# One modulated transformer layer with softmax attention, gated linear attention and FFN

A Trainium2 kernel in Tile, and a series of changes to it. Each change is traced through the code, then its result is given.

The kernel normalises and modulates 256 latent and 256 context tokens, projects them, runs gated linear attention and softmax attention, merges both and applies the feed-forward part. TensorE multiplies operands split into a high and a low part (`split`, `wsplit`), and ScalarE and VectorE do the splits, the evacuations and the elementwise work. The opening walks the 16 row tiles of `D` in groups, with `mod_both` producing the scale and shift of the next group while the current one is projected. PSUM is shared between the `acc` banks of the projections, one `main` bank and three `side` banks; most large SBUF tiles share the tag `M`. Data and slot dependencies are tracked from the accesses to each tile, and `in_order`, `pin`, `opening` and `chain` add edges that fix an order of issue.

## The inputs

The reference program's inputs, by name, type and shape:

~~~text
x: float32 [1, 256, 2048]
c: float32 [1, 2048]
ctx: float32 [1, 256, 2048]
c_ctx: float32 [2048]
w_mod: float32 [1, 2048, 12288]
b_mod: float32 [1, 12288]
g_mix: float32 [1, 2048]
w_in: float32 [1, 2048, 13344]
q_norm: float32 [1, 128]
k_norm: float32 [1, 128]
attn_sink: float32 [1, 16]
w_gate_f: float32 [1, 16, 1024]
b_gate_f: float32 [1, 1024]
w_gate_b: float32 [1, 16, 1024]
b_gate_b: float32 [1, 1024]
gla_norm: float32 [1, 512]
w_attn_o: float32 [1, 2048, 2048]
w_gla_o: float32 [1, 2048, 2048]
w_out: float32 [1, 2048, 2048]
g_ffn: float32 [1, 2048]
w_up: float32 [1, 2048, 11264]
conv_w: float32 [1, 3, 11264]
conv_b: float32 [1, 11264]
w_down: float32 [1, 5632, 2048]
~~~

## The kernel

This version passes the check below. Parts that the changes do not touch are left out, as marked.

~~~python
from contextlib import ExitStack
import numpy as np
import concourse.bass as bass
import concourse.tile as tile
from concourse import mybir
F32 = mybir.dt.float32
F32R = mybir.dt.float32r
U8 = mybir.dt.uint8
AF = mybir.ActivationFunctionType
ALU = mybir.AluOpType
AX = mybir.AxisListType
PSUM = bass.MemoryType.PSUM
P = 128
D = 2048
T = 256
KT = D // P
HD = 128
GRID_W = 64
EPS = 1e-6
NEG = -3.0e38
QA, KA, VA, QB, KB, VB, RB = 0, 2048, 2560, 3072, 4096, 5120, 7168
LR, GA, GB = 9216, 9248, 11296
DFF = 5632
SCALE = HD ** -0.5
def layer_kernel(ctx, tc, A, out):
    nc = tc.nc
    V, S, G, PE = nc.vector, nc.scalar, nc.gpsimd, nc.tensor
    pool = lambda *a, **k: ctx.enter_context(tc.tile_pool(*a, **k))
# ... lines 29 to 40 left out
    def M(name, shape, dt=F32):
        return big.tile(shape, dt, name=name, tag="M")
    def W2(tag, name, shape, dt=F32):
        return f2.tile(shape, dt, name=name, tag=tag, bufs=F2_BUFS[tag])
    def bank(name, shape=(P, 512), side=False):
        return ps.tile(list(shape), F32, name=name, tag="side" if side else "main", bufs=3 if side else 1)
    def split(hi, lo, src):
        S.activation(hi, src, AF.Copy)
        return V.tensor_tensor(lo, src, hi.bitcast(F32), op=ALU.subtract).ins
    def in_order(*ins):
        for a, b in zip(ins, ins[1:]):
            tc.add_manual_dep(b, a.name, mybir.DependencyInfo(
                mybir.DependencyClass.NoSync, mybir.DependencyReason.DATA), reason="order")
    last, pin = [None], [None]
    opening = []
    def pe_seq(i):
        if opening and opening[0] is not i.ins:
            in_order(opening[0], i.ins)
            opening[:] = [i.ins]
        return i
    def mm(*a, **k):
        r = pe_seq(PE.matmul(*a, **k))
        last[0] = r.ins
        return r
    def after(i):
        if pin[0] is not None:
            tc.add_manual_dep(i.ins, pin[0].name, mybir.DependencyInfo(
                mybir.DependencyClass.NoSync, mybir.DependencyReason.DATA), reason="place among the products")
        return i
    def mm_b(*a, **k):
        return pe_seq(after(PE.matmul(*a, **k)))
    def turn_b(*a):
        return pe_seq(after(PE.transpose(*a)))
    chain = [None]
    def load(dst, src):
        d = nc.sync.dma_start(dst, src).ins
        if chain and chain[-1] is None:
            chain[:] = [d]
        elif chain:
            tc.add_manual_dep(d, chain[-1].name, mybir.DependencyInfo(
                mybir.DependencyClass.NoSync, mybir.DependencyReason.DATA), reason="order of loads")
            chain[:] = [d]
        return d
    ident = cst.tile([P, P], F32, name="ident")
# ... lines 85 to 87 left out
    crow = sm.tile([32, P], F32, name="crow", tag="t128", bufs=2)
    nc.scalar.dma_start(crow[0:16, :], A["c"][0].rearrange("(k p) -> k p", p=P))
    nc.scalar.dma_start(crow[16:32, :], A["c_ctx"].rearrange("(k p) -> k p", p=P))
    sel = cst.tile([P, 34], F32, name="sel")
    G.dma_start(sel, A["k_sel"])
    ones = cst.tile([P, P], F32, name="ones")
# ... lines 94 to 99 left out
    csd = dram.tile([KT, P], F32, name="csd")
# ... lines 101 to 105 left out
    def columns(name, parts, eng=G, put=None):
        rows = sm.tile([P, P], F32, name="rows", tag="t128", bufs=2)
        n = 0
        for ap in parts:
            k = ap.shape[0] // P
            eng.dma_start(rows[n:n + k, :], ap.rearrange("(k p) -> k p", p=P))
            n += k
        t = cst.tile([P, n], F32, name=name)
        def turn():
            pt = bank("pt_" + name, (P, P))
            turn_b(pt[:, :n], rows[:n, :], ident[:n, :n])
            V.tensor_copy(t, pt[:, :n])
        if put is None:
            turn()
        else:
            put(turn)
        return t
# ... lines 123 to 129 left out
    def defer(n, fn):
        later.append([n, fn])
    def flush():
        while later:
            later.pop(0)[1]()
    def aside():
        if beside:
            beside[2] += beside[1]
            while beside[2] >= 1.0:
                beside[2] -= 1.0
                next(beside[0], None)
    def midway():
        if beside:
            pin[0] = last[0]
            aside()
            pin[0] = None
# ... lines 146 to 159 left out
    def wload(src):
        n = src.shape[0] // P
        raw = wr.tile([P, 2, 512], F32, name="raw", tag="raw")
        load(raw[:, 0:n, :], src.rearrange("(c p) d -> p c d", p=P))
        return raw
    hold, last_lo = [], [None]
    early, hold_hi = [], []
    def wsplit(src):
        if early and isinstance(early[0], tuple):
            return early.pop(0)
        return wsplit_raw(early.pop(0) if early else wload(src), src.shape[0] // P)
    def wsplit_raw(raw, n=2):
        with tc.high_priority():
            hi = wh.tile([P, 2, 512], F32R, name="whi", tag="whi")
            lo = wh.tile([P, 2, 512], F32R, name="wlo", tag="wlo")
            j = S.activation(hi[:, 0:n, :], raw[:, 0:n, :], AF.Copy).ins
            i = V.tensor_tensor(lo[:, 0:n, :], raw[:, 0:n, :], hi[:, 0:n, :].bitcast(F32), op=ALU.subtract).ins
            before = hold.pop(0) if hold else None
            if before is not None:
                in_order(before, i)
            before = hold_hi.pop(0) if hold_hi else None
            if before is not None:
                in_order(before, j)
            last_lo[0] = i
        return hi, lo
    def proj_nat(w, r0, c0, kts, lhs, evac, by_tile=False, mid=None):
        banks = [acc.tile([P, 512], F32, name="acc", tag="acc") for _ in lhs]
        mms = []
        for k0 in kts[::2]:
            tick()
            nk = min(2, kts[-1] + 1 - k0)
            hi, lo = wsplit(w[r0 + k0 * P:r0 + (k0 + nk) * P, c0:c0 + 512])
            def part0(i):
                for k in range(nk):
                    kt = k0 + k
                    ahi, alo = lhs[i](kt)
                    mm(banks[i], ahi, hi[:, k, :], start=(kt == kts[0]), stop=False)
                    mms.append(mm(banks[i], alo, hi[:, k, :], start=False, stop=False).ins)
            def part1(i):
                for k in range(nk):
                    kt = k0 + k
                    mms.append(mm(banks[i], lhs[i](kt)[0], lo[:, k, :], start=False,
                                         stop=(kt == kts[-1])).ins)
            if by_tile and k0 + nk > kts[-1]:
                for i in range(len(lhs)):
                    part0(i)
                    part1(i)
                    if i:
                        in_order(end, mms[-4])
                    end = mms[-1]
            else:
                for part in (part0, part1):
                    for i in range(len(lhs)):
                        part(i)
                    if part is part0:
                        (mid or midway)()
        for i in range(len(lhs)):
            evac(i, banks[i])
    def proj_T(w, c0, kts, rhs, evac, mid=None):
        n = len(rhs)
        per = 2 // n
        banks = [acc.tile([P, 512], F32, name="acc", tag="acc") for _ in range(4 // per)]
        for k0 in kts[::2]:
            tick()
            nk = min(2, kts[-1] + 1 - k0)
            hi, lo = wsplit(w[k0 * P:(k0 + nk) * P, c0:c0 + 512])
            for part in range(2):
                if part:
                    (mid or midway)()
                for f in range(4):
                    for k in range(nk):
                        kt = k0 + k
                        w_ = (lo if part else hi)[:, k, f * P:(f + 1) * P]
                        for i, r in enumerate(rhs):
                            b = (f % per) if n == 1 else i
                            o = banks[f // per][:, b * T:(b + 1) * T]
                            ahi, alo = r(kt)
                            mm(o, w_, ahi, start=(kt == kts[0] and b == 0 and part == 0),
                                      stop=(kt == kts[-1] and part == 1), skip_group_check=True)
                            if part == 0:
                                mm(o, w_, alo, start=False, stop=False, skip_group_check=True)
        for i in range(len(banks)):
            evac(i, banks[i])
    def proj_pair(w, c0, kts, pair, banks, evac):
        for k0 in kts[::2]:
            tick()
# ... lines 246 to 251 left out
            for f in range(4):
                for k in range(nk):
                    mm(banks[f][:, 0:T], lo[:, k, f * P:(f + 1) * P], pair(k0 + k)[:, 0, :],
                              start=False, stop=(k0 + k == kts[-1]), skip_group_check=True)
        for f in range(4):
            evac(f, banks[f])
    ALL = list(range(KT))
    def mod_both(part, t0, n, dst, put=None):
        a = []
        c0, w = part * D + t0 * P, n * P
        nk = 16 // n
        def step(k0):
            if k0 == 0:
                a.append(bank(f"pm{part}_{t0}", (P, w), side=True))
            raw = M("mraw", [P, nk, w])
            load(raw, w_mod[k0 * P:(k0 + nk) * P, c0:c0 + w].rearrange("(c p) d -> p c d", p=P))
            for k in range(nk):
                kt = k0 + k
                q = 32 * (kt % 4)
                mm_b(a[0][q:q + 32, :], cS[:, kt, :], raw[:, k, :], start=(kt < 4), stop=(kt >= 12))
            if k0 == KT - nk:
                tr = W2("fb", "mtr", [P, n, 4, 32])
                V.transpose(tr.rearrange("p a b c -> p (a b c)"), a[0])
                a.append(tr)
                if put is not None:
                    put(end)
        def end():
            pc = bank(f"pcol{part}_{t0}", (32, n * 4, 2))
            mm_b(pc, sel[:, 0:32], a[1].rearrange("p a b c -> p (a b) c")[:, :, 0:2], start=True, stop=True)
            pv = pc.rearrange("p (a b) c -> p b c a", b=4)
            for b4 in range(4):
                V.tensor_copy(dst[32 * b4:32 * b4 + 32, :, t0:t0 + n], pv[:, b4, :, :])
            b0 = part * 16 + t0
            d = dst[:, :, t0:t0 + n]
            V.tensor_tensor(d, d, bmod[:, b0:b0 + n].unsqueeze(1).to_broadcast([P, 2, n]), op=ALU.add)
        steps = [lambda k0=k0: step(k0) for k0 in range(0, KT, nk)]
        return steps if put is not None else steps + [end]
    def mod_latent(parts, begin=None):
        seq = [(part, dst, h, j) for h in range(2) for part, dst in parts for j in range(KT)]
        raws, row = {}, []
        def get(i):
            if 0 <= i < len(seq) and i not in raws:
                part, _, h, j = seq[i]
                raws[i] = wr.tile([P, 2, 512], F32, name="raw", tag="raw").rearrange("p a b -> p (a b)")
                load(raws[i], A["w_modT"][part - 2, h, j])
        def half(h):
            row[:] = [f2.tile([P, 1024], F32, name="csrow", tag="mod", bufs=1)]
            load(row[0], csd[8 * h:8 * h + 8, :].rearrange("k p -> (k p)").partition_broadcast(P))
        def step(i):
            part, dst, h, j = seq[i]
            get(i)
            get(i + 1)
            d = dst[:, j:j + 1]
            b0 = part * 16 + j
            i0 = V.tensor_tensor_reduce(out=raws[i], in0=raws[i], in1=row[0], scale=1.0,
                                        scalar=d if h else bmod[:, b0:b0 + 1],
                                        op0=ALU.mult, op1=ALU.add, accum_out=d).ins
            if begin is not None and i == 0:
                in_order(begin, i0)
            in_order(last_lo[0], i0)
        n = len(seq) // 2
        idle_ = lambda: None
        return ([lambda: half(0), idle_] + [lambda i=i: step(i) for i in range(n)]
                + [lambda: half(1), idle_] + [lambda i=i: step(i) for i in range(n, 2 * n)])
    def rows_from_cols(name, col):
        pt = bank("pt_" + name, (KT, P), side=True)
        turn_b(pt, col, ident)
        row = sm.tile([KT, P], F32, name="row", tag="t128", bufs=2)
        S.activation(row, pt, AF.Copy)
        d = dram.tile([KT, P], F32, name="d" + name)
        G.dma_start(d, row)
        r = M(name, [P, D])
        G.dma_start(r, d.rearrange("k p -> (k p)").partition_broadcast(P))
        return r
    shift1 = cst.tile([P, 2, KT], F32, name="shift1")
    scale1 = cst.tile([P, 2, KT], F32, name="scale1")
    shift2 = cst.tile([P, KT], F32, name="shift2")
    scale2 = cst.tile([P, KT], F32, name="scale2")
    gcol1 = cst.tile([P, KT], F32, name="gcol1")
    gcol2 = cst.tile([P, KT], F32, name="gcol2")
    def rms_scale(ss, n, shape):
        v = sm.tile(shape, F32, name="msq", tag="msq")
        r = sm.tile(shape, F32, name="rstd", tag="rstd")
        t = sm.tile(shape, F32, name="newt", tag="newt")
        V.tensor_scalar(v, ss, 1.0 / n, EPS, op0=ALU.mult, op1=ALU.add)
        S.activation(r, v, AF.Ln)
        S.activation(r, r, AF.Exp, scale=-0.5)
        V.tensor_tensor(t, r, r, op=ALU.mult)
        V.tensor_tensor(t, t, v, op=ALU.mult)
        V.tensor_scalar(t, t, -0.5, 1.5, op0=ALU.mult, op1=ALU.add)
        V.tensor_tensor(r, r, t, op=ALU.mult)
        return r
# ... lines 344 to 350 left out
    def load_tokens(s):
        x = []
        for t in range(2):
            x_ = x00
            if s or t:
                x_ = M(f"x{s}{t}", [P, D])
                load(x_, A["ctx" if s else "x"][0][t * P:(t + 1) * P, :])
            x.append(x_)
        return x
    def square(eng, x_, t, ss):
        junk = (kbt, vb0)[t].rearrange("p a b -> p (a b)")
        if eng is S:
            return S.activation(junk, x_, AF.Square, accum_out=ss[:, t:t + 1]).ins
        return V.scalar_tensor_tensor(junk, x_, 1.0, x_, op0=ALU.mult, op1=ALU.mult,
                                      accum_out=ss[:, t:t + 1]).ins
# ... lines 366 to 380 left out
    def factors(ss):
        cols = rms_scale(ss, D, [P, 2])
        dgs = [sm.tile([P, P], F32, name="dg", tag="t128", bufs=2) for _ in range(2)]
        for t in range(2):
            V.tensor_scalar(dgs[t], ident, cols[:, t:t + 1], None, op0=ALU.mult)
        return dgs
    def factor_row(s, dgs):
        pr = bank("pr", (P, T), side=True)
        for t in range(2):
            pe_seq(PE.matmul(pr[:, t * P:(t + 1) * P], ones[:, 0:P], dgs[t], start=True, stop=True))
        r = W2("fa", f"rrow{s}", [P, T])
        S.activation(r, pr, AF.Copy)
        rrow1.append(r)
    def h_tok(s, t):
        return lambda kt: (hh[s][kt // 8][:, kt % 8, t * P:(t + 1) * P],
                           hl[s][kt // 8][:, kt % 8, t * P:(t + 1) * P])
    def h_all(s):
        return lambda kt: (hh[s][kt // 8][:, kt % 8, :], hl[s][kt // 8][:, kt % 8, :])
    h_x = [h_tok(0, 0), h_tok(0, 1)]
    h_xc = h_x + [h_tok(1, 0), h_tok(1, 1)]
    def affine_split(hi, lo, xk, row, scale, shift):
        a = V.scalar_tensor_tensor(xk, xk, scale, row, op0=ALU.mult, op1=ALU.mult)
        S.activation(hi, xk, AF.Identity, bias=shift)
        b = V.scalar_tensor_tensor(lo, xk, shift, hi.bitcast(F32), op0=ALU.add, op1=ALU.subtract)
        return a.ins, b.ins
    def affine_scale(s, t0, n):
        sc = scale1[:, s, t0:t0 + n]
        V.scalar_tensor_tensor(sc, sc, 1.0, gmix[:, t0:t0 + n], op0=ALU.add, op1=ALU.mult)
        for kt in range(t0, t0 + n):
            xk = xr[2 * s + kt // 8][:, kt % 8, :]
            V.scalar_tensor_tensor(xk, xk, scale1[:, s, kt:kt + 1], rrow1[s], op0=ALU.mult, op1=ALU.mult)
    def affine_shift(s, t0, n):
        for kt in range(t0, t0 + n):
            xk = xr[2 * s + kt // 8][:, kt % 8, :]
            sh = shift1[:, s, kt:kt + 1]
            hi, lo = hh[s][kt // 8][:, kt % 8, :], hl[s][kt // 8][:, kt % 8, :]
            j = S.activation(hi, xk, AF.Identity, bias=sh).ins
            i = V.scalar_tensor_tensor(lo, xk, sh, hi.bitcast(F32), op0=ALU.add, op1=ALU.subtract).ins
        return i, j
    def add_to(dst, first):
        def evac(i, b):
            if first:
                S.activation(dst(i), b, AF.Copy)
            else:
                V.tensor_tensor(dst(i), dst(i), b, op=ALU.add)
        return evac
    hh, hl = [[], []], [[], []]
    def more_h(half):
        for s in range(2):
            hh[s].append(M(f"h{s}{half}hi", [P, 8, T], F32R))
            hl[s].append(M(f"h{s}{half}lo", [P, 8, T], F32R))
    warm = acc.tile([P, 512], F32, name="warm", tag="acc")
    def idle(n):
        for _ in range(n):
            pe_seq(PE.transpose(warm[:, 0:P], ident, ident))
    x_t = load_tokens(0)
    sums = [sm.tile([P, 2], F32, name="ss0", tag="ss0", bufs=2) for _ in range(2)]
# ... lines 438 to 440 left out
    turn_tokens(0, 1, x_t[1])
    turn_c1[0]()
    (a0, a1, ea), (b0, b1, eb) = mods[0]
    a0()
# ... lines 445 to 453 left out
    idle(6)
    eb()
    idle(14)
    more_h(0)
    qb0 = [W2("fc", "qb0", [P, 512]) for _ in range(4)]
    kts = ALL[0:2]
    early.extend(wload(w_in[0:2 * P, QB + j * 512:QB + j * 512 + 512]) for j in range(2))
    x_t = load_tokens(1)
    raws = [wload(w_in[0:2 * P, c:c + 512]) for c in (KB, VB)]
    i, j = affine_shift(0, *groups[0])
    hold.append(i)
    hold_hi.extend([None, j])
    proj_T(w_in, QB, kts, [h_all(0)], add_to(lambda i: qb0[i], True))
    sq0 = square(S, x_t[0], 0, sums[1])
    sq1 = square(V, x_t[1], 1, sums[1])
    proj_T(w_in, QB + 512, kts, [h_all(0)], add_to(lambda i: qb0[2 + i], True))
    in_order(last_lo[0], sq1)
    hold_hi.append(sq0)
    hold.append(sq1)
# ... lines 473 to 483 left out
    def mid_k():
        ea()
        b0()
        for s in range(2):
            affine_scale(s, *groups[1])
    def mid_v():
        eb()
        hi.append(affine_shift(0, *groups[1])[1])
    def evac_v(i, b):
        if i < 2:
            V.tensor_copy(vb0[:, i, :], b)
        else:
            in_order(hi[0], S.activation(vb0[:, i, :], b, AF.Copy).ins)
    hi = []
    proj_T(w_in, KB, kts, [h_all(0), h_all(1)], add_to(lambda i: kbt[:, i, :], True), mid=mid_k)
    b1()
    early.extend(wload(w_in[2 * P:4 * P, c:c + 512]) for c in (QB, QB + 512, KB, VB))
    proj_nat(w_in, 0, VB, kts, h_xc, evac_v, mid=mid_v)
    affine_shift(1, *groups[1])
    for gi, (t0, n) in enumerate(groups):
        if gi == 0:
            continue
        kts = ALL[t0:t0 + n]
        flush()
        while bg_steps:
            bg_steps.pop(0)()
        flush()
        if gi + 1 < len(groups):
            bg_steps.extend(mods[gi + 1][0] + mods[gi + 1][1])
            ticks = 4 * ((n + 1) // 2)
            bg_rate[:] = [(1.4 if gi > 1 else 1.0) * len(bg_steps) / ticks + 0.01, 0.0]
        if t0 == 8:
            more_h(1)
        for s in range(2):
            if gi > 1:
                affine_scale(s, t0, n)
                affine_shift(s, t0, n)
            if s == 0:
                for j in range(2):
                    proj_T(w_in, QB + j * 512, kts, [h_all(0)], add_to(lambda i, j=j: qb0[2 * j + i], False))
        proj_T(w_in, KB, kts, [h_all(0), h_all(1)], add_to(lambda i: kbt[:, i, :], False))
        proj_nat(w_in, 0, VB, kts, h_xc, add_to(lambda i: vb0[:, i, :], False), mid=flush if gi == 1 else None)
        opening.clear()
    chain.clear()
    cw0 = columns("cw0", [A["conv_w"][0, 0], A["b_gate_f"][0], A["b_gate_b"][0]])
    nbg = cw0[:, 88:104]
    V.tensor_scalar(nbg, nbg, -1.0, None, op0=ALU.mult)
    lmask = cst.tile([P, 7, P], U8, name="lmask")
    lm = M("lm", [P, 7, P])
    G.dma_start(lm, A["k_lmask"])
    V.tensor_copy(lmask, lm)
    wtm = M("wtm", [P, 1024])
    for j in range(4):
        G.dma_start(wtm[32 * j:32 * j + 16, :], A["w_gate_f"][0])
        G.dma_start(wtm[32 * j + 16:32 * j + 32, :], A["w_gate_b"][0])
    wgl = M("wgl", [P, 2048], F32R)
    wg = wgl[:, 0:1024]
    lr = wgl[:, 1024:2048].rearrange("p (d t) -> p d t", d=2)
    S.activation(wg, wtm, AF.Copy)
    V.tensor_tensor(wg[64:P, :], wtm[64:P, :], wg[64:P, :].bitcast(F32), op=ALU.subtract)
    wlr = W2("fb", "wlr", [P, KT, 32])
    G.dma_start(wlr, w_in[:, LR:LR + 32].rearrange("(k p) d -> p k d", p=P))
    pl = bank("plr")
    for k4 in range(4):
        for s in range(2):
            for part in (hh, hl):
                for k in range(4):
                    kt = 4 * k4 + k
                    PE.matmul(pl[32 * k:32 * k + 32, s * T:(s + 1) * T], wlr[:, kt, :],
                              part[s][kt // 8][:, kt % 8, :].bitcast(F32),
                              start=(k4 == 0 and s == 0 and part is hh),
                              stop=(k4 == 3 and part is hl), skip_group_check=True)
    lrp = W2("fb", "lrp", [P, 512])
    S.activation(lrp, pl, AF.Copy)
    pl = bank("plr2")
    for j in range(4):
        PE.matmul(pl[32 * j:32 * j + 32, :], sel[:, 0:32], lrp, start=True, stop=True)
    for d in range(2):
        mk = sel[:, 32 + d:33 + d]
        S.activation(lr[:, d, :], pl, AF.Identity, scale=mk)
        for q in (32, 96):
            r = lr[q:q + 32, d, :]
            V.scalar_tensor_tensor(r, pl[q:q + 32, :], mk[q:q + 32, :], r.bitcast(F32),
                                   op0=ALU.mult, op1=ALU.subtract)
    ssg = sm.tile([P, 4, 2], F32, name="ssg", bufs=1)
    og = []
    def q_evac(half):
        def eq(i, b):
            S.activation(qbt[:, half * 4 + 2 * i:half * 4 + 2 * i + 2, :],
                         b.rearrange("p (f t) -> p f t", f=2), AF.Copy, scale=1.0 / 16)
        return eq
    def gla_A(h, kb, qb, res):
        k_ = kb[:, (h % 2) * 2:(h % 2) * 2 + 2, 0:T]
        kc = kb[:, (h % 2) * 2:(h % 2) * 2 + 2, T:2 * T]
        q_ = qb[:, 2 * h:2 * h + 2, :]
        R = M("segs", [P, 4, 2, T])
        PF, SB, SX, PX = (R[:, i] for i in range(4))
# ... lines 581 to 599 left out
        at = sm.tile([P, 2, P], F32, name="at", tag="at", bufs=1)
# ... lines 601 to 606 left out
        def halves(x, m):
            v = x.rearrange("p d (n two h) -> p (d n) two h", two=2, h=m)
            return v[:, :, 0, :], v[:, :, 1, :]
        def products(lv, q2, k2):
            pa = bank("pa", (P, 2, P), side=True)
            for t in range(2):
                tq = t if lv < 7 else 1 - t
                for dt in range(2):
                    mm_b(pa[:, t, :], k2[:, dt, t * P:(t + 1) * P],
                              q2[:, dt, tq * P:(tq + 1) * P], start=(dt == 0), stop=(dt == 1))
            if lv < 7:
                V.copy_predicated(at, lmask[:, lv:lv + 1, :].to_broadcast([P, 2, P]), pa)
            else:
                split(ats[0][:, 0], ats[0][:, 1], at)
                split(ats[1][:, 0], ats[1][:, 1], pa)
        ats = [W2("fc", "ats", [P, 2, 2, P], F32R) for _ in range(2)]
        for lv in range(8):
            m = 1 << lv
            n = T // m
            pfL, pfR = halves(PF, m)
# ... lines 627 to 634 left out
            k2 = k_
            if lv:
                k2 = W2("fa", "k2", [P, 2, T])
                kL, kR = halves(k2, m)
                S.activation(kL, sxL, AF.Exp, scale=-1.0 / 16)
                S.activation(kR, pxR, AF.Exp, scale=-1.0 / 16)
                V.tensor_tensor(k2, k2, k_, op=ALU.mult)
            if lv < 7:
                V.tensor_tensor(sxL, sxL, pfR[:, :, m - 1:m].to_broadcast([P, n, m]), op=ALU.add)
                V.tensor_tensor(pxR, pxR, sbL[:, :, 0:1].to_broadcast([P, n, m]), op=ALU.add)
            V.tensor_tensor(pfR, pfR, pfL[:, :, m - 1:m].to_broadcast([P, n, m]), op=ALU.add)
            V.tensor_tensor(sbL, sbL, sbR[:, :, 0:1].to_broadcast([P, n, m]), op=ALU.add)
            if lv:
                products(lv - 1, *prev)
            prev = q2, k2
            yield
        products(7, *prev)
        q2 = W2("fa", "q2", [P, 2, T])
        q3 = W2("fa", "q3", [P, 2, T])
        for dst, e in ((q2, PF), (q3, SB)):
            S.activation(dst, e, AF.Exp, scale=-1.0 / 16)
            V.tensor_tensor(dst, dst, q_, op=ALU.mult)
        kf = W2("fa", "kf", [P, 2, T])
        kg = W2("fa", "kg", [P, 2, T])
        tot = sm.tile([P, 2], F32, name="tot", tag="tot", bufs=2)
# ... lines 660 to 666 left out
        for dt in range(2):
            S.activation(kf[:, dt, :], kf[:, dt, :], AF.Exp, scale=1.0 / 16, bias=tot[:, dt:dt + 1])
        S.activation(kg, kg, AF.Exp, scale=-1.0 / 16)
        V.tensor_tensor(kf, kf, kc, op=ALU.mult)
        V.tensor_tensor(kg, kg, kc, op=ALU.mult)
        yield
        yield
        pa = bank("pa", (P, 2, T), side=True)
        for t in range(2):
            for i, (kk, qq) in enumerate(((kf, q2), (kg, q3))):
                for dt in range(2):
                    mm_b(pa[:, t, :], kk[:, dt, t * P:(t + 1) * P], qq[:, dt, :],
                              start=(i == 0 and dt == 0), stop=(i == 1 and dt == 1))
        atc = [W2("fc", "atc", [P, 2, T], F32R) for _ in range(2)]
        split(atc[0], atc[1], pa)
        res.extend((ats, atc))
    def gla_o(h, a, vh, vl):
        ats, atc = a
        if h % 2 == 0:
            og.append(M(f"og{h}", [P, 2, 2, 512]))
        for t in range(2):
            po = bank("po", side=True)
            n = 0
            for s in range(4):
                if s < 2:
                    i = 0 if s == t else 1
                    ah, al = ats[i][:, 0, s, :], ats[i][:, 1, s, :]
                else:
                    ah = atc[0][:, s - 2, t * P:(t + 1) * P]
                    al = atc[1][:, s - 2, t * P:(t + 1) * P]
                for x_, y_ in ((ah, vh), (ah, vl), (al, vh)):
                    mm_b(po, x_, y_[:, s, :], start=(n == 0), stop=(n == 11))
                    n += 1
            S.activation(og[h // 2][:, h % 2, t, :], po, AF.Copy)
            junk = W2("fb", "junk", [P, 512])
            S.activation(junk, po, AF.Square, accum_out=ssg[:, h, t:t + 1])
    def v_block(c0, name):
        vh, vl = M(name + "h", [P, 4, 512], F32R), M(name + "l", [P, 4, 512], F32R)
        proj_nat(w_in, 0, c0, ALL, h_xc, lambda i, b: split(vh[:, i, :], vl[:, i, :], b))
        return vh, vl
    bg_steps.extend(mod_latent(((3, shift2), (4, scale2), (2, gcol1))))
    bg_rate[:] = [0.3, 0.0]
    qbt = M("qb", [P, 8, T])
    for i in range(4):
        q_evac(i // 2)(i % 2, qb0[i])
    def with_gla(h, kb, block):
        res = []
        beside[:] = [gla_A(h, kb, qbt, res), 0.85, 0.0]
        v = block()
        for _ in beside[0]:
            pass
        beside.clear()
        return res, v
    def kb_block():
        kb = M("kb1", [P, 4, 512])
        proj_T(w_in, KB + 512, ALL, [h_all(0), h_all(1)], lambda i, b: S.activation(kb[:, i, :], b, AF.Copy))
        return kb
    a, kb1 = with_gla(0, kbt, kb_block)
    v = M("v0h", [P, 4, 512], F32R), M("v0l", [P, 4, 512], F32R)
    for i in range(4):
        split(v[0][:, i, :], v[1][:, i, :], vb0[:, i, :])
    gla_o(0, a, *v)
    for h in (1, 2, 3):
        a, v = with_gla(h, kb1 if h > 1 else kbt, lambda h=h: v_block(VB + h * 512, f"v{h}"))
        if h < 3:
            gla_o(h, a, *v)
    defer(1, lambda: gla_o(3, a, *v))
    att = M("att", [P, 2048])
    amask = att[:, 0:1024].rearrange("p (a b) -> p a b", a=2)
    rq = att[:, 1024:1536].rearrange("p (t c d) -> p t c d", t=2, c=2)
    rk = att[:, 1536:2048].rearrange("p (t c d) -> p t c d", t=2, c=2)
    G.dma_start(amask, A["k_amask"])
    rope = W2("fc", "rope", [P, 2, 2, P])
    G.dma_start(rope, A["k_rope"])
    norms = W2("fb", "norms", [P, 2, P])
    G.dma_start(norms[:, 0, :], A["q_norm"][0].partition_broadcast(P))
    G.dma_start(norms[:, 1, :], A["k_norm"][0].partition_broadcast(P))
    sink = cst.tile([P, 16], F32, name="sink")
    G.dma_start(sink, A["attn_sink"][0].partition_broadcast(P))
    for i, r in enumerate((rq, rk)):
        for t in range(2):
# ... lines 748 to 751 left out
    def norm_rope(b, r, t, tag):
        y = W2(tag, "y", [P, 4, P])
        S.activation(y, b.rearrange("p (h d) -> p h d", h=4), AF.Copy)
        sq = W2("fc", "sq", [P, 512])
        S.activation(sq, y.rearrange("p h d -> p (h d)"), AF.Square)
        s4 = sm.tile([P, 4], F32, name="s4", tag="s4")
# ... lines 758 to 760 left out
        z = sq.rearrange("p (h d) -> p h d", h=4)
        if r is None:
            V.tensor_tensor(z, y, norms[:, 1:2, :].to_broadcast([P, 4, P]), op=ALU.mult)
            return z
# ... lines 765 to 770 left out
    kTh, kTl = M("kTh", [P, 4, 512], F32R), M("kTl", [P, 4, 512], F32R)
    def ka_evac(i, b):
        z = norm_rope(b, rk if i < 2 else None, i % 2, "fa")
        def turn():
            pt = bank("ptk", (P, 4, P))
            for h in range(4):
                turn_b(pt[:, h, :], z[:, h, :], ident)
            split(kTh[:, :, i * P:(i + 1) * P], kTl[:, :, i * P:(i + 1) * P], pt)
        defer(2 + i, turn)
    bg_rate[0] = 1.6
    proj_nat(w_in, 0, KA, ALL, h_xc, ka_evac)
    vah, val = v_block(VA, "va")
    oh, ol = [], []
    def qa_block(g):
        qT = M("qT", [P, 2, 4, T], F32R)
        def evac(t, b):
            z = norm_rope(b, rq, t, "fc")
            def turn():
                pt = bank("ptq", (P, 4, P))
                for h in range(4):
                    turn_b(pt[:, h, :], z[:, h, :], ident)
                split(qT[:, 0, :, t * P:(t + 1) * P], qT[:, 1, :, t * P:(t + 1) * P], pt)
            defer(2 + t, turn)
        proj_nat(w_in, 0, QA + g * 512, ALL, h_x, evac)
        return qT
    def attend(g, qT):
# ... lines 797 to 799 left out
        for t in range(2):
            mx = sm.tile([P, 4], F32, name="mx", tag="mx")
            es = sm.tile([P, 4], F32, name="es", tag="es")
            ds_ = sm.tile([P, 4], F32, name="ds", tag="ds")
            sc = []
            for h in range(4):
                qh, ql = (qT[:, i, h, t * P:(t + 1) * P] for i in range(2))
                pS = bank("pS", side=True)
                mm_b(pS, qh, kTh[:, g, :], start=True, stop=False)
                mm_b(pS, qh, kTl[:, g, :], start=False, stop=False)
                mm_b(pS, ql, kTh[:, g, :], start=False, stop=True)
                s_ = W2("fa", "s", [P, 512])
# ... lines 812 to 829 left out
            for k in range(4):
                pt = bank("ptp", (P, 4, P), side=True)
                for h in range(4):
                    turn_b(pt[:, h, :], sc[h][:, k * P:(k + 1) * P], ident)
                th = W2("fb", "pth", [P, 512], F32R)
                tl = W2("fb", "ptl", [P, 512], F32R)
                pf = pt.rearrange("p a b -> p (a b)")
                split(th, tl, pf)
                vk_h, vk_l = vah[:, k, g * P:(g + 1) * P], val[:, k, g * P:(g + 1) * P]
                mm_b(po, vk_h, th, start=(k == 0), stop=False)
                mm_b(po, vk_h, tl, start=False, stop=False)
                mm_b(po, vk_l, th, start=False, stop=(k == 3))
                if k in (1, 3):
                    yield
            q4 = slice((g % 2) * 4, (g % 2) * 4 + 4)
            split(oh[g // 2][:, q4, t * P:(t + 1) * P], ol[g // 2][:, q4, t * P:(t + 1) * P],
                  po.rearrange("p (a b) -> p a b", a=4))
    bg_rate[0] = 0.0
    qTs = qa_block(0)
    m1 = [[W2("fc", "m1", [P, 512]) for _ in range(2)]]
    def ga_block():
        proj_nat(w_in, 0, GA, ALL, h_x, lambda t, b: S.activation(m1[0][t], b, AF.Copy))
    for g in range(4):
        beside[:] = [attend(g, qTs), 0.7, -2.9]
        qTs = qa_block(g + 1) if g < 3 else ga_block()
        for _ in beside[0]:
            pass
        beside.clear()
    bg_rate[0] = 0.52
    glan = W2("fb", "glan", [P, 512])
    G.dma_start(glan, A["gla_norm"][0].partition_broadcast(P))
    rg = rms_scale(ssg, 512, [P, 4, 2])
    gh = [M(f"gh{i}", [P, 8, T], F32R) for i in range(2)]
    gl = [M(f"gl{i}", [P, 8, T], F32R) for i in range(2)]
    def to_T(src, hi, lo, j, t):
        pt = bank("pto", (P, 4, P), side=True)
        for k in range(4):
            turn_b(pt[:, k, :], src[:, k * P:(k + 1) * P], ident)
        q4 = slice((j % 2) * 4, (j % 2) * 4 + 4)
        split(hi[j // 2][:, q4, t * P:(t + 1) * P], lo[j // 2][:, q4, t * P:(t + 1) * P], pt)
    for j in range(4):
        def rb_evac(t, b, j=j):
            o_ = og[j // 2][:, j % 2, t, :]
            s_ = W2("fc", "sr", [P, 512])
            S.activation(s_, b, AF.Silu)
            V.scalar_tensor_tensor(o_, o_, rg[:, j, t:t + 1], glan, op0=ALU.mult, op1=ALU.mult)
            V.tensor_tensor(s_, s_, o_, op=ALU.mult)
            defer(4 + t, lambda: to_T(s_, gh, gl, j, t))
        proj_nat(w_in, 0, RB + j * 512, ALL, h_x, rb_evac)
    def tok(hi, lo, t):
        return lambda kt: (hi[kt // 8][:, kt % 8, t * P:(t + 1) * P],
                           lo[kt // 8][:, kt % 8, t * P:(t + 1) * P])
    sig = []
    mh = [M(f"mh{i}", [P, 8, T], F32R) for i in range(2)]
    ml = [M(f"ml{i}", [P, 8, T], F32R) for i in range(2)]
    cw1 = columns("cw1", [A["conv_w"][0, 1]], put=lambda fn: defer(6, fn))
    cw2 = columns("cw2", [A["conv_w"][0, 2]], put=lambda fn: defer(6, fn))
    more = []
    defer(12, lambda: more.append(columns("cb", [A["conv_b"][0]], put=lambda fn: defer(6, fn))))
# ... lines 889 to 894 left out
        def at_evac(t, b, a1=a1, j=j):
            if j == 0:
                S.activation(a1[t], a1[t], AF.Sigmoid)
            V.tensor_tensor(a1[t], b, a1[t], op=ALU.mult)
# ... lines 899 to 901 left out
        def mg_evac(t, b, j=j, a1=a1, a2=a2):
            V.tensor_tensor(a2[t], b, a2[t], op=ALU.mult)
            V.tensor_tensor(a2[t], a2[t], a1[t], op=ALU.add)
            defer(3 + t, lambda: to_T(a2[t], mh, ml, j, t))
# ... lines 906 to 917 left out
    ub = sm.tile([P, 4], F32, name="ub", bufs=1)
    def shifted(f, h):
        raw = wr.tile([P, 2, 512], F32, name="raw", tag="raw").rearrange("p a b -> p (a b)")
        load(raw, A["w_upT"][f, h])
        i = V.tensor_tensor_reduce(out=raw, in0=raw, in1=srow[0][:, h * 1024:h * 1024 + 1024], scale=1.0,
                                   scalar=ub[:, f:f + 1] if h else 0.0,
                                   op0=ALU.mult, op1=ALU.add, accum_out=ub[:, f:f + 1]).ins
        in_order(last_lo[0], i)
# ... lines 926 to 928 left out
    ss1 = sm.tile([P, 2, 4], F32, name="ss1", bufs=1)
    added, turned = [], []
    s1 = sm.tile([P, 2], F32, name="s1", bufs=1)
    def first_sums():
        V.tensor_reduce(s1, ss1[:, :, 0:3], op=ALU.add, axis=AX.X)
        V.tensor_scalar(s1, s1, 1.0 / D, EPS, op0=ALU.mult, op1=ALU.add)
# ... lines 935 to 962 left out
    fac = sm.tile([P, 2, 4], F32, name="fac", bufs=1)
    rrow = W2("fb", "rrow", [P, T])
    small, dgs = [], []
    for t in range(2):
# ... lines 967 to 973 left out
        dg = sm.tile([P, P], F32, name="dg", tag="t128", bufs=2)
# ... lines 975 to 978 left out
    def second_norm():
        pr = bank("pr2", (P, T), side=True)
        for t in range(2):
            mm_b(pr[:, t * P:(t + 1) * P], ones[:, 0:P], dgs[t], start=True, stop=True)
        S.activation(rrow, pr, AF.Copy)
        for kt in range(KT):
            affine_split(h2[kt // 4][:, kt % 4, 0, :], h2[kt // 4][:, kt % 4, 1, :], x1T[kt // 8][:, kt % 8, :],
                         rrow, scale2[:, kt:kt + 1], shift2[:, kt:kt + 1])
# ... lines 987 to 989 left out
    def up_banks(side):
        if side == 0:
            return [acc.tile([P, 512], F32, name="acc", tag="acc") for _ in range(4)]
        return [bank("accs", side=(f > 0)) for f in range(4)]
    cb, = more
    w_up, w_down = A["w_up"][0], A["w_down"][0]
    for half, blocks in enumerate((range(0, 6), range(6, 11))):
# ... lines 997 to 999 left out
        for i, j in enumerate(blocks):
            u = [[W2("fc", "u", [P, 2, T]) for _ in range(2)] for _ in range(2)]
            def up_evac(f, b, side, j=j, u=u, i=i, ah=ah, al=al):
                p_ = f // 2
                uu = u[side][p_]
# ... lines 1005 to 1048 left out
def _consts():
    p = np.arange(P)
    ident = np.eye(P, dtype=np.float32)
    sel = np.zeros((P, 34), np.float32)
    sel[p, p % 32] = 1.0
    sel[:, 32] = p % 32 < 16
    sel[:, 33] = p % 32 >= 16
    lmask = np.zeros((P, 7, P), np.float32)
    for lv in range(7):
        lmask[:, lv, :] = ((p[:, None] >> lv) ^ (p[None, :] >> lv)) == 1
    amask = np.zeros((P, 2, 512), np.float32)
    amask[:, 0, P:2 * P] = np.where(p[None, :] <= p[:, None], 0.0, NEG)
    amask[:, 1, 0:P] = np.where(p[None, :] >= p[:, None], 0.0, NEG)
    t = np.arange(T)
    n_freq = HD // 4
    inv = (np.float32(10000.0) ** (-np.arange(n_freq, dtype=np.float32) / np.float32(n_freq))).astype(np.float32)
    row = (t // GRID_W).astype(np.float32)
    col = (t % GRID_W).astype(np.float32)
    ang = np.concatenate([row[:, None] * inv, col[:, None] * inv], axis=1).astype(np.float32)
    c, s = np.cos(ang), np.sin(ang)
    tab = np.stack([np.concatenate([c, c], 1), np.concatenate([-s, s], 1)], axis=1).astype(np.float32)
    rope = np.ascontiguousarray(tab.reshape(2, P, 2, P).transpose(1, 0, 2, 3))
    return {"k_ident": ident, "k_sel": sel, "k_lmask": lmask,
            "k_amask": amask, "k_rope": rope}
_INS = ["x", "c", "ctx", "c_ctx", "w_mod", "b_mod", "g_mix", "w_in", "q_norm", "k_norm", "attn_sink",
        "w_gate_f", "b_gate_f", "w_gate_b", "b_gate_b", "gla_norm", "w_attn_o", "w_gla_o", "w_out",
        "g_ffn", "w_up", "conv_w", "conv_b", "w_down"]
def kernel(**inputs):
    import concourse.bacc as bacc
    from concourse.bass_utils import run_bass_kernel_spmd
    nc = bacc.Bacc("TRN2", target_bir_lowering=False, num_devices=1,
                   dynamic_dma_scratch_size=4096)
    arrays, aps = {}, {}
    data = {n: np.asarray(inputs[n]) for n in _INS}
    w_mod = np.asarray(data["w_mod"])
    data["w_modT"] = w_mod[0, :, 2 * D:].T.reshape(4, KT, P, 2, 1024).transpose(0, 3, 1, 2, 4)
    data["w_mod"] = w_mod[:, :, :2 * D]
    data["w_upT"] = data["w_up"][0, :, 0:512].T.reshape(4, P, 2, 1024).transpose(0, 2, 1, 3)
    data.update(_consts())
    for name, v in data.items():
        a = np.ascontiguousarray(v)
        arrays[f"in_{name}"] = a
        aps[name] = nc.dram_tensor(f"in_{name}", a.shape, mybir.dt.from_np(a.dtype), kind="ExternalInput").ap()
    out = nc.dram_tensor("out_0", (1, T, D), F32, kind="ExternalOutput").ap()
    with tile.TileContext(nc) as tc:
        with ExitStack() as ctx:
            layer_kernel(ctx, tc, aps, out)
    r = run_bass_kernel_spmd(nc, [arrays], core_ids=[0])
    return r.results[0]["out_0"]
~~~

## The check

Each version is built for the chip and then run in the instruction-level simulator with its race detector on. The run must end, and the outputs must be finite and agree with the reference within bounds. A version can fail by a data race (a PSUM bank conflict among them), a semaphore race, a deadlock, NaN or inf, wrong values, a read of memory that it has not written, or a refusal by the build. The simulator fills memory that was never written with NaN and refuses most reads of bytes that still belong to an earlier tile. Tile gives a tile its slot at its first write; tiles of one tag take their slots in the order in which the code first writes them, while other ready work may be reordered; a deadlock over slots is found when the kernel is built.

## Change 1, to the kernel above

~~~diff
--- before.py
+++ after.py
@@ -276,7 +276,7 @@
                 if put is not None:
                     put(end)
         def end():
-            pc = bank(f"pcol{part}_{t0}", (32, n * 4, 2))
+            pc = bank(f"pcol{part}_{t0}", (32, n * 4, 2), side=True)
             mm_b(pc, sel[:, 0:32], a[1].rearrange("p a b c -> p (a b) c")[:, :, 0:2], start=True, stop=True)
             pv = pc.rearrange("p (a b) c -> p b c a", b=4)
             for b4 in range(4):
@@ -460,6 +460,16 @@
     early.extend(wload(w_in[0:2 * P, QB + j * 512:QB + j * 512 + 512]) for j in range(2))
     x_t = load_tokens(1)
     raws = [wload(w_in[0:2 * P, c:c + 512]) for c in (KB, VB)]
+    wlr = W2("fb", "wlr", [P, KT, 32])
+    load(wlr.rearrange("p k d -> p (k d)"), A["k_wlr"])
+    pl = bank("plr")
+    def low_rank(kts):
+        for kt in kts:
+            q = 32 * (kt % 4)
+            for s in range(2):
+                pe_seq(PE.matmul(pl[q:q + 32, s * T:(s + 1) * T], wlr[:, kt, :],
+                                 xr[2 * s + kt // 8][:, kt % 8, :], start=(kt < 4 and s == 0),
+                                 stop=(kt >= 12), skip_group_check=True))
     i, j = affine_shift(0, *groups[0])
     hold.append(i)
     hold_hi.extend([None, j])
@@ -500,6 +510,7 @@
     early.extend(wload(w_in[2 * P:4 * P, c:c + 512]) for c in (QB, QB + 512, KB, VB))
     proj_nat(w_in, 0, VB, kts, h_xc, evac_v, mid=mid_v)
     affine_shift(1, *groups[1])
+    low_rank(kts)
     for gi, (t0, n) in enumerate(groups):
         if gi == 0:
             continue
@@ -523,6 +534,7 @@
                     proj_T(w_in, QB + j * 512, kts, [h_all(0)], add_to(lambda i, j=j: qb0[2 * j + i], False))
         proj_T(w_in, KB, kts, [h_all(0), h_all(1)], add_to(lambda i: kbt[:, i, :], False))
         proj_nat(w_in, 0, VB, kts, h_xc, add_to(lambda i: vb0[:, i, :], False), mid=flush if gi == 1 else None)
+        low_rank(kts)
         opening.clear()
     chain.clear()
     cw0 = columns("cw0", [A["conv_w"][0, 0], A["b_gate_f"][0], A["b_gate_b"][0]])
@@ -541,20 +553,15 @@
     lr = wgl[:, 1024:2048].rearrange("p (d t) -> p d t", d=2)
     S.activation(wg, wtm, AF.Copy)
     V.tensor_tensor(wg[64:P, :], wtm[64:P, :], wg[64:P, :].bitcast(F32), op=ALU.subtract)
-    wlr = W2("fb", "wlr", [P, KT, 32])
-    G.dma_start(wlr, w_in[:, LR:LR + 32].rearrange("(k p) d -> p k d", p=P))
-    pl = bank("plr")
-    for k4 in range(4):
-        for s in range(2):
-            for part in (hh, hl):
-                for k in range(4):
-                    kt = 4 * k4 + k
-                    PE.matmul(pl[32 * k:32 * k + 32, s * T:(s + 1) * T], wlr[:, kt, :],
-                              part[s][kt // 8][:, kt % 8, :].bitcast(F32),
-                              start=(k4 == 0 and s == 0 and part is hh),
-                              stop=(k4 == 3 and part is hl), skip_group_check=True)
+    pb = bank("plb", (P, 2), side=True)
+    for kt in ALL:
+        q = 32 * (kt % 4)
+        PE.matmul(pb[q:q + 32, :], wlr[:, kt, :], shift1[:, :, kt], start=(kt < 4), stop=(kt >= 12))
+    pbs = sm.tile([P, 2], F32, name="pbs", bufs=1)
+    S.activation(pbs, pb, AF.Copy)
     lrp = W2("fb", "lrp", [P, 512])
-    S.activation(lrp, pl, AF.Copy)
+    for s in range(2):
+        S.activation(lrp[:, s * T:(s + 1) * T], pl[:, s * T:(s + 1) * T], AF.Identity, bias=pbs[:, s:s + 1])
     pl = bank("plr2")
     for j in range(4):
         PE.matmul(pl[32 * j:32 * j + 32, :], sel[:, 0:32], lrp, start=True, stop=True)
@@ -1084,6 +1091,7 @@
     data["w_modT"] = w_mod[0, :, 2 * D:].T.reshape(4, KT, P, 2, 1024).transpose(0, 3, 1, 2, 4)
     data["w_mod"] = w_mod[:, :, :2 * D]
     data["w_upT"] = data["w_up"][0, :, 0:512].T.reshape(4, P, 2, 1024).transpose(0, 2, 1, 3)
+    data["k_wlr"] = data["w_in"][0, :, LR:LR + 32].reshape(KT, P, 32).transpose(1, 0, 2).reshape(P, KT * 32)
     data.update(_consts())
     for name, v in data.items():
         a = np.ascontiguousarray(v)
~~~

The low-rank projection now accumulates into `pl` group by group from the scaled, unshifted `xr`, with the shift added through `pb`, and `pcol` moves to `side`. Two things are to be checked: whether `pl` can keep the one `main` slot until `lrp` without a circular wait involving `pt_cw0`, and whether `low_rank` plus `pbs` covers every `kt` once with scaled `xr`.

The first write of `pl` is the first matmul of `low_rank(kts)` ahead of the group loop; its last read is the pair of `AF.Identity` activations into `lrp`. `main` has one buffer. In that span `mod_both` uses `side` for `pm` and now `pcol`, the projections use `acc`, and `pt_cw0` is the `main` tile left. Its transpose waits for `lrp`. `lrp` needs `pl` and `pbs`, whose `pb` is on `side` and reads `wlr` and `shift1`. After `opening.clear()`, `pe_seq` adds no edge from that transpose to the `pb` matmuls. Before `lrp` only the negation of `nbg` reads `cw0`, and nothing that `lrp` needs comes from it, so `lrp` finishes, then `pt_cw0` and `plr2` follow.

The call ahead of the loop has `ALL[0:2]`, and each iteration passes the `kts` that its own projections sum, so 16 tiles occur once. `affine_scale` updates `xk` in place; `affine_shift` only reads it. With `s == 0`, `kt` 0 to 3 open quadrants 0, 32, 64 and 96; the `s == 1` columns then find clear bits, which the Trainium skill's PSUM page says are overwritten. `pb` sums `wlr` against `shift1` by the same quadrants, so the bias supplies exactly the missing shift.

Verdict: it passes the check.

Result: the version passed the check.

## Change 2, to the kernel above

~~~diff
--- before.py
+++ after.py
@@ -202,6 +202,8 @@
                                          stop=(kt == kts[-1])).ins)
             if by_tile and k0 + nk > kts[-1]:
                 for i in range(len(lhs)):
+                    if i == len(lhs) // 2:
+                        midway()
                     part0(i)
                     part1(i)
                     if i:
@@ -644,6 +646,8 @@
                 V.tensor_tensor(pxR, pxR, sbL[:, :, 0:1].to_broadcast([P, n, m]), op=ALU.add)
             V.tensor_tensor(pfR, pfR, pfL[:, :, m - 1:m].to_broadcast([P, n, m]), op=ALU.add)
             V.tensor_tensor(sbL, sbL, sbR[:, :, 0:1].to_broadcast([P, n, m]), op=ALU.add)
+            if lv == 1:
+                yield
             if lv:
                 products(lv - 1, *prev)
             prev = q2, k2
@@ -700,9 +704,10 @@
             S.activation(og[h // 2][:, h % 2, t, :], po, AF.Copy)
             junk = W2("fb", "junk", [P, 512])
             S.activation(junk, po, AF.Square, accum_out=ssg[:, h, t:t + 1])
-    def v_block(c0, name):
+    def v_block(c0, name, by_tile=False):
         vh, vl = M(name + "h", [P, 4, 512], F32R), M(name + "l", [P, 4, 512], F32R)
-        proj_nat(w_in, 0, c0, ALL, h_xc, lambda i, b: split(vh[:, i, :], vl[:, i, :], b))
+        proj_nat(w_in, 0, c0, ALL, h_xc, lambda i, b: split(vh[:, i, :], vl[:, i, :], b),
+                 by_tile=by_tile)
         return vh, vl
     bg_steps.extend(mod_latent(((3, shift2), (4, scale2), (2, gcol1))))
     bg_rate[:] = [0.3, 0.0]
@@ -711,7 +716,7 @@
         q_evac(i // 2)(i % 2, qb0[i])
     def with_gla(h, kb, block):
         res = []
-        beside[:] = [gla_A(h, kb, qbt, res), 0.85, 0.0]
+        beside[:] = [gla_A(h, kb, qbt, res), 0.91, 0.0]
         v = block()
         for _ in beside[0]:
             pass
@@ -727,7 +732,7 @@
         split(v[0][:, i, :], v[1][:, i, :], vb0[:, i, :])
     gla_o(0, a, *v)
     for h in (1, 2, 3):
-        a, v = with_gla(h, kb1 if h > 1 else kbt, lambda h=h: v_block(VB + h * 512, f"v{h}"))
+        a, v = with_gla(h, kb1 if h > 1 else kbt, lambda h=h: v_block(VB + h * 512, f"v{h}", h == 3))
         if h < 3:
             gla_o(h, a, *v)
     defer(1, lambda: gla_o(3, a, *v))
@@ -778,8 +783,10 @@
             split(kTh[:, :, i * P:(i + 1) * P], kTl[:, :, i * P:(i + 1) * P], pt)
         defer(2 + i, turn)
     bg_rate[0] = 1.6
-    proj_nat(w_in, 0, KA, ALL, h_xc, ka_evac)
-    vah, val = v_block(VA, "va")
+    proj_nat(w_in, 0, KA, ALL, h_xc, ka_evac, by_tile=True)
+    vah, val = v_block(VA, "va", True)
+    glan = att[:, 1536:2048]
+    G.dma_start(glan, A["gla_norm"][0].partition_broadcast(P))
     oh, ol = [], []
     def qa_block(g):
         qT = M("qT", [P, 2, 4, T], F32R)
~~~

This adds a `midway()` inside the `by_tile` ending, uses that ending for more blocks, adds a yield to `gla_A`, raises its rate, and loads `gla_norm` into `att`. Two things are to be checked: whether the `pin` edges and `in_order(end, mms[-4])` together form no cycle, and whether the load into `att[:, 1536:2048]` lands only after the last read of `rk`.

`after` draws an edge from `pin[0]`, a product already traced, to a newly traced `mm_b` or `turn_b`. `in_order(end, mms[-4])` goes from the last product of tile `i - 1` to the second of tile `i`'s six products. With four tiles the new `midway()` runs at `i == 2`, when `last[0]` is tile 1's last product, which is also `end`. Both kinds of edge therefore leave `end` towards later instructions, and neither returns from the `gla_A` work to a product. Every edge follows trace order, so there is no cycle. In the `KA` and `VA` blocks `beside` is empty and `midway` does nothing. Each bank still receives `part0` before `part1`, and `for _ in beside[0]` traces whatever steps the rate and the extra `yield` leave over.

`rk` is `att[:, 1536:2048]`. `ka_evac` hands it to `norm_rope` for `i < 2`, called inside `proj_nat`; the deferred `turn` transposes `z` and does not read `rk`. The DMA is traced after the `VA` block, so access tracking makes it wait for those readers. `amask` and `rq` occupy columns 0 to 1535. The later `W2("fb", "glan", [P, 512])` rebinds the name that `rb_evac` reads.

Verdict: it passes the check.

Result: the version passed the check.

## Change 3, on top of change 2

~~~diff
--- before.py
+++ after.py
@@ -732,7 +732,7 @@
         split(v[0][:, i, :], v[1][:, i, :], vb0[:, i, :])
     gla_o(0, a, *v)
     for h in (1, 2, 3):
-        a, v = with_gla(h, kb1 if h > 1 else kbt, lambda h=h: v_block(VB + h * 512, f"v{h}", h == 3))
+        a, v = with_gla(h, kb1 if h > 1 else kbt, lambda h=h: v_block(VB + h * 512, f"v{h}"))
         if h < 3:
             gla_o(h, a, *v)
     defer(1, lambda: gla_o(3, a, *v))
@@ -863,8 +863,6 @@
             pass
         beside.clear()
     bg_rate[0] = 0.52
-    glan = W2("fb", "glan", [P, 512])
-    G.dma_start(glan, A["gla_norm"][0].partition_broadcast(P))
     rg = rms_scale(ssg, 512, [P, 4, 2])
     gh = [M(f"gh{i}", [P, 8, T], F32R) for i in range(2)]
     gl = [M(f"gl{i}", [P, 8, T], F32R) for i in range(2)]
~~~

The third V block returns to the default ending, and the later `glan` tile and its load are removed, so `rb_evac` reads `glan` from `att`. Two things are to be checked: whether `att[:, 1536:2048]` keeps `gla_norm` intact through the last `rb_evac`, and whether `att` can hold its `M` slot that long without a circular wait involving `gh` and `gl`.

The DMA into `att[:, 1536:2048]` is traced before `qa_block(0)`. `rk`, on the same bytes, is last read in the `KA` block, traced earlier; `amask` (columns 0 to 1023) and `rq` (1024 to 1535) are disjoint from it. With the `W2` line gone, the closure `rb_evac` resolves `glan` to this `[P, 512]` view. Its `V.scalar_tensor_tensor` is a tracked reader, so it waits for the DMA, and `att` is released only after the last such reader, `j == 3`, `t == 1`. The third V block, back on `by_tile=False`, still gives each bank `part0` before `part1`.

While `attend(3)` runs, `kTh`, `kTl`, `vah`, `val` and one `qT` hold five `M` slots. `for _ in beside[0]` traces its end before the `RB` blocks, and it reads nothing they produce, so those five slots come free. The `M` tiles first written from there to the last `rb_evac` are two `gh` and two `gl`, through `to_T`: four tiles for five slots, with `att` still held. `mh` and `ml` are first written after the `RB` blocks, and no `rb_evac` needs them. No wait leads back to `att`.

Verdict: it passes the check.

Result: the version passed the check.

## Change 4, on top of change 1

~~~diff
--- before.py
+++ after.py
@@ -510,7 +510,6 @@
     early.extend(wload(w_in[2 * P:4 * P, c:c + 512]) for c in (QB, QB + 512, KB, VB))
     proj_nat(w_in, 0, VB, kts, h_xc, evac_v, mid=mid_v)
     affine_shift(1, *groups[1])
-    low_rank(kts)
     for gi, (t0, n) in enumerate(groups):
         if gi == 0:
             continue
@@ -537,9 +536,8 @@
         low_rank(kts)
         opening.clear()
     chain.clear()
-    cw0 = columns("cw0", [A["conv_w"][0, 0], A["b_gate_f"][0], A["b_gate_b"][0]])
+    cw0 = columns("cw0", [A["conv_w"][0, 0], A["b_gate_f"][0], A["b_gate_b"][0]], put=turn_c1.append)
     nbg = cw0[:, 88:104]
-    V.tensor_scalar(nbg, nbg, -1.0, None, op0=ALU.mult)
     lmask = cst.tile([P, 7, P], U8, name="lmask")
     lm = M("lm", [P, 7, P])
     G.dma_start(lm, A["k_lmask"])
@@ -562,6 +560,8 @@
     lrp = W2("fb", "lrp", [P, 512])
     for s in range(2):
         S.activation(lrp[:, s * T:(s + 1) * T], pl[:, s * T:(s + 1) * T], AF.Identity, bias=pbs[:, s:s + 1])
+    turn_c1[1]()
+    V.tensor_scalar(nbg, nbg, -1.0, None, op0=ALU.mult)
     pl = bank("plr2")
     for j in range(4):
         PE.matmul(pl[32 * j:32 * j + 32, :], sel[:, 0:32], lrp, start=True, stop=True)
~~~

This removes the `low_rank(kts)` call ahead of the group loop and moves the transpose of `cw0` and the negation of `nbg` after `lrp`. Two things are to be checked: whether `turn_c1[1]` is the `cw0` turn and runs before every read of `cw0`, and whether `pl` still receives every `kt`, with a `start` matmul opening each quadrant.

`turn_c1[0]()` runs before `a0()`. With `put=turn_c1.append`, `columns` stores its `turn` as the next entry, and `turn_c1[1]()` runs it straight before the negation of `nbg`, ahead of every `gla_A` step. The lines it moved past (`lmask`, `wgl`, `pb`, `lrp`) do not touch `cw0`. This place holds.

The removed call had `ALL[0:2]`, and the loop skips `gi == 0`. Group 1 covers rows `2 * P:4 * P`, so `kt` 2 and 3 open quadrants 64 and 96. Quadrants 0 and 32 were opened by `kt` 0 and 1. The first product on quadrant 0 is now `kt == 4`, with `start` false. The `main` slot still carries the `pt` tile of `turn_c1[0]()`, whose fp32 `turn_b(pt[:, :n], ...)` wrote all 128 partitions. The Trainium skill's PSUM page states that such a transpose sets the written bits, that a start clears only its own quadrants, and that a matmul without start adds where the bit is set. So `kt == 4` reads the earlier tile's bytes through `pl`, which the simulator refuses. A chip would silently add them. The missing `kt` 0 and 1 terms are a second fault, visible only when outputs are compared.

Verdict: it reads memory that it has not written, or goes out of bounds.

Result: the version read memory that it had not written, or went out of bounds.

~~~text
RuntimeError: Attempt to read data for psum tensor plr_321 (id: 17) accessed memory that's potentially conflicting with
  - pt_c1_174 (line 46, 
~~~

## Change 5, on top of change 1

~~~diff
--- before.py
+++ after.py
@@ -276,7 +276,7 @@
                 if put is not None:
                     put(end)
         def end():
-            pc = bank(f"pcol{part}_{t0}", (32, n * 4, 2), side=True)
+            pc = bank(f"pcol{part}_{t0}", (32, n * 4, 2))
             mm_b(pc, sel[:, 0:32], a[1].rearrange("p a b c -> p (a b) c")[:, :, 0:2], start=True, stop=True)
             pv = pc.rearrange("p (a b) c -> p b c a", b=4)
             for b4 in range(4):
~~~

This returns the `pcol` bank in `end()` from the `side` tag to the `main` tag. Two things are to be checked: whether each `pcol` tile can get the single `main` slot given the span from the first write of `pl` to its read into `lrp`, and whether the remaining `low_rank` matmuls can finish without needing `scale1` values from a `pcol` that waits for `pl`.

`bank` gives `main` one buffer (`bufs=3 if side else 1`). `pl` takes it at the `low_rank(kts)` call ahead of the group loop and gives it back after the two activations into `lrp`, which stand after the whole loop. Inside the loop, `gi == 1` queues `mods[gi + 1]`. Group 0 is `ALL[0:2]` and group 1 loads rows `2 * P:4 * P`, so the queued group has `t0 == 4`. Its `end` first writes a `pcol` tile with `mm_b(pc, ...)`. That write stands later in the code than the first write of `pl`, so it cannot take the slot first: one slot, one holder, none free.

`affine_scale` for that group reads `scale1[:, s, t0:t0 + n]`, which `end` fills from `pv`, a view of that `pcol`. `low_rank` for `kt == 4` multiplies the `xr` that `affine_scale` updates in place. The circle closes: `pcol` waits for the slot of `pl`; `pl` waits for `lrp`; `lrp` waits for the `kt == 4` products; they wait for `affine_scale`, and that waits for `pcol`. Reordering cannot break it, and the build stops.

Verdict: it deadlocks.

Result: the version deadlocked.

~~~text
DeadlockException: Deadlock detected!
Tile csrow_7484 (needed by I-7485, InstDMACopy from kernel.py::76) is waiting for a slot of tag 'mod' of pool 'f2' (bufs=1); all of that tag's slots are held by csrow_2386.
Tile rows_7537 (needed by I-7538, InstDMACopy from kernel.py::111) is waiting for a slot of tag 't128' of pool 'sm' (bufs=2); all of that tag's slots are held by rows_2058, rows_7534.
Tile pcol1_4_743 (needed by I-744, InstMatmult from kernel.py::71) is waiting for a slot of tag 'main' of pool 'ps' (bufs=1); all of that tag's slots are held by plr_321.
[cut]
~~~

## Change 6, on top of change 1

~~~diff
--- before.py
+++ after.py
@@ -276,7 +276,7 @@
                 if put is not None:
                     put(end)
         def end():
-            pc = bank(f"pcol{part}_{t0}", (32, n * 4, 2), side=True)
+            pc = bank(f"pcol{part}_{t0}", (32, n * 4, 2))
             mm_b(pc, sel[:, 0:32], a[1].rearrange("p a b c -> p (a b) c")[:, :, 0:2], start=True, stop=True)
             pv = pc.rearrange("p (a b) c -> p b c a", b=4)
             for b4 in range(4):
@@ -510,7 +510,6 @@
     early.extend(wload(w_in[2 * P:4 * P, c:c + 512]) for c in (QB, QB + 512, KB, VB))
     proj_nat(w_in, 0, VB, kts, h_xc, evac_v, mid=mid_v)
     affine_shift(1, *groups[1])
-    low_rank(kts)
     for gi, (t0, n) in enumerate(groups):
         if gi == 0:
             continue
~~~

This puts the `pcol` bank back on the `main` tag and removes the `low_rank(kts)` call ahead of the group loop. Two things are to be checked: whether every `kt`, including those of `groups[0]` with their `start` flags, still reaches `pl`, and whether each `pcol` tile can get the one `main` slot without a circular wait on `pl`.

The removed call had `kts = ALL[0:2]`, and the loop does `continue` at `gi == 0`. So `kt` 0 and 1 no longer reach `pl`, and quadrants 0 and 32 lose the `start` that opened them. That is a fault in the values, but it needs a run to show; slots are settled earlier, at the build.

`main` has one buffer. The first write of `pl` is now `low_rank(kts)` at the end of iteration `gi == 1`, with `kt` 2 and 3. The modulation of the group at 4 is queued at the start of that iteration, and its `VB` block flushes deferred work ahead of the call. The group with `t0 == 8` has an index of at least 3, since groups 0 to 2 start at 0, 2 and 4; its steps are queued at `gi` 2 or later, so its `pcol` comes after `pl` in the order of the tag. `pl` keeps the slot until `lrp`. `lrp` needs the products of `kt == 8`; they need `xr` from `affine_scale`; that needs `scale1`, copied from `pv` of that `pcol`; and that `pcol` needs the slot of `pl`. With 0 free slots the circle is closed and the build fails.

Verdict: it deadlocks.

Result: the version deadlocked.

~~~text
DeadlockException: Deadlock detected!
Tile csrow_7480 (needed by I-7481, InstDMACopy from kernel.py::76) is waiting for a slot of tag 'mod' of pool 'f2' (bufs=1); all of that tag's slots are held by csrow_2382.
Tile rows_7533 (needed by I-7534, InstDMACopy from kernel.py::111) is waiting for a slot of tag 't128' of pool 'sm' (bufs=2); all of that tag's slots are held by rows_2054, rows_7530.
Tile pcol1_8_1012 (needed by I-1013, InstMatmult from kernel.py::71) is waiting for a slot of tag 'main' of pool 'ps' (bufs=1); all of that tag's slots are held by plr_321.
If the tiles on a line above must be live at the same time, raise bufs= for their tag or give some of them another tag.
  line 1100, in kernel: with tile.TileContext(nc) as tc:
~~~

## Change 7, on top of change 1

~~~diff
--- before.py
+++ after.py
@@ -276,7 +276,7 @@
                 if put is not None:
                     put(end)
         def end():
-            pc = bank(f"pcol{part}_{t0}", (32, n * 4, 2), side=True)
+            pc = bank(f"pcol{part}_{t0}", (32, n * 4, 2))
             mm_b(pc, sel[:, 0:32], a[1].rearrange("p a b c -> p (a b) c")[:, :, 0:2], start=True, stop=True)
             pv = pc.rearrange("p (a b) c -> p b c a", b=4)
             for b4 in range(4):
@@ -537,9 +537,8 @@
         low_rank(kts)
         opening.clear()
     chain.clear()
-    cw0 = columns("cw0", [A["conv_w"][0, 0], A["b_gate_f"][0], A["b_gate_b"][0]])
+    cw0 = columns("cw0", [A["conv_w"][0, 0], A["b_gate_f"][0], A["b_gate_b"][0]], put=turn_c1.append)
     nbg = cw0[:, 88:104]
-    V.tensor_scalar(nbg, nbg, -1.0, None, op0=ALU.mult)
     lmask = cst.tile([P, 7, P], U8, name="lmask")
     lm = M("lm", [P, 7, P])
     G.dma_start(lm, A["k_lmask"])
~~~

This puts the `pcol` bank back on `main`, hands the `cw0` transpose to `turn_c1.append`, and drops the negation of `nbg`. Two things are to be checked: whether `pcol` and `pl` can share the single `main` slot without a circular wait, and whether `cw0` is written, and `nbg` has the sign its readers expect, before they are read.

`pl` is first written by `low_rank(kts)` ahead of the group loop and last read by the activations into `lrp`, after it. `main` holds one tile, so from that first matmul no slot is free. At `gi == 1` the loop queues `mods[gi + 1]`, the group with `t0 == 4`, because groups 0 and 1 cover `kt` 0 to 3. Its `end` calls `bank(f"pcol{part}_{t0}", ...)`, now on `main`, and `mm_b(pc, ...)` must wait for `pl`. `end` then copies `pv` into `dst`; for `scale1`, `affine_scale` reads that copy and rescales `xr`, which `low_rank` multiplies for `kt == 4`. `lrp` needs that product. So `pcol` waits for `pl`, `pl` for `lrp`, `lrp` for the product, the product for `affine_scale`, and `affine_scale` for `pcol`. No order of other ready work releases the slot.

`columns` with `put=turn_c1.append` stores `turn` in place of running it. The diff takes away the immediate `turn()` and the `-1.0` multiply and adds neither back, leaving `cw0` unfilled and `nbg` without its sign change. The circular wait is found when the kernel is built.

Verdict: it deadlocks.

Result: the version deadlocked.

~~~text
DeadlockException: Deadlock detected!
Tile csrow_7480 (needed by I-7481, InstDMACopy from kernel.py::76) is waiting for a slot of tag 'mod' of pool 'f2' (bufs=1); all of that tag's slots are held by csrow_2382.
Tile rows_7800 (needed by I-7801, InstDMACopy from kernel.py::111) is waiting for a slot of tag 't128' of pool 'sm' (bufs=2); all of that tag's slots are held by rows_7530, rows_7533.
Tile pcol1_4_743 (needed by I-744, InstMatmult from kernel.py::71) is waiting for a slot of tag 'main' of pool 'ps' (bufs=1); all of that tag's slots are held by plr_321.
[cut]
~~~
